# A change to a kernel

A Trainium2 kernel in Tile. Each change is traced through the code before it is run; then its result is given, and at the end why.

## The inputs

From the reference program:

~~~python
D_MODEL = 1024
BATCH = 1
SEQ = 2048
DEPTH = 2
N_EVEN = (DEPTH + 1) // 2
N_ODD = DEPTH // 2
NSA_HEADS = 8
NSA_KV_HEADS = 2
NSA_GROUP = NSA_HEADS // NSA_KV_HEADS
NSA_HEAD_DIM = 64
NSA_WIDTH = NSA_HEADS * NSA_HEAD_DIM
NSA_KV_WIDTH = NSA_KV_HEADS * NSA_HEAD_DIM
CMP_BLOCK = 32
CMP_STRIDE = 16
SLC_BLOCK = 64
SLC_TOPK = 8
WINDOW = 512
Q_BLOCK = 128
FORCE_BONUS = 1e4
NEG_INF = -1e30
SGU_GROUPS = 8
SGU_GROUP_DIM = 64
SGU_WIDTH = SGU_GROUPS * SGU_GROUP_DIM
SGU_CHUNK = 128
CONV_WIDTH = D_MODEL
CONV_KERNEL = 31
RMS_EPS = 1e-6
LN_EPS = 1e-5
EVEN_SPLIT_SIZES = (NSA_WIDTH, NSA_KV_WIDTH, NSA_KV_WIDTH, NSA_KV_WIDTH, NSA_KV_WIDTH,
                    NSA_KV_WIDTH, NSA_KV_WIDTH, 3 * NSA_HEADS, NSA_WIDTH,
                    SGU_WIDTH, SGU_WIDTH, SGU_WIDTH)
EVEN_IN_WIDTH = sum(EVEN_SPLIT_SIZES)
EVEN_MIX_WIDTH = NSA_WIDTH + SGU_WIDTH
kernel_name = "nsa_sgu_conformer_hybrid"
_first_inputs = setup_inputs
_narrow_inputs = setup_inputs
~~~

The reference program's inputs, by name, type and shape:

~~~text
x: float32 [1, 2048, 1024]
norm_pre: float32 [2, 1024]
norm_post: float32 [2, 1024]
even_w_in: float32 [1, 1024, 3352]
even_cmp_k_pe: float32 [1, 32, 64]
even_cmp_k_w1: float32 [1, 2048, 64]
even_cmp_k_w2: float32 [1, 64, 64]
even_cmp_v_pe: float32 [1, 32, 64]
even_cmp_v_w1: float32 [1, 2048, 64]
even_cmp_v_w2: float32 [1, 64, 64]
even_sgu_ln_g: float32 [1, 512]
even_sgu_ln_b: float32 [1, 512]
even_sgu_w: float32 [1, 8, 128, 128]
even_sgu_b: float32 [1, 8, 128]
even_w_out: float32 [1, 1024, 1024]
odd_w_in: float32 [1, 1024, 3072]
odd_dw_w: float32 [1, 31, 1024]
odd_dw_b: float32 [1, 1024]
odd_ln_g: float32 [1, 1024]
odd_ln_b: float32 [1, 1024]
odd_w_out: float32 [1, 1024, 1024]
~~~

## The kernel

This version passes the check below. Parts that the changes do not touch are left out, as marked.

~~~python
from contextlib import ExitStack
import concourse.bass as bass
import concourse.tile as tile
from concourse import mybir
from concourse.masks import make_identity
from concourse._compat import with_exitstack
F32 = mybir.dt.float32
F32R = mybir.dt.float32r
I32 = mybir.dt.int32
BF16 = mybir.dt.bfloat16
AF = mybir.ActivationFunctionType
ALU = mybir.AluOpType
AX = mybir.AxisListType
PSUM = bass.MemoryType.PSUM
DRAM = bass.MemoryType.DRAM
P = 128
S = 2048
D = 1024
KT = D // P
NT = S // P
HALF = 1024
NEG = -1e30
LOWEST = -3e38
PICKED = 1e30
TAPS = 31
RMS_EPS = 1e-6
# ... lines 27 to 32 stand in the diff
    def __getitem__(self, i):
        p, k, *rest = i
        return self.parts[k // 4][(p, k % 4, *rest)]
def merge(a, na, b, nb):
    ia = ib = 0
    while a is not None or b is not None:
        if b is None or (a is not None and ia * nb <= ib * na):
            if next(a, merge) is merge:
                a = None
            ia += 1
        else:
            if next(b, merge) is merge:
                b = None
            ib += 1
class Trunk:
    def __init__(self, ctx, tc, args):
        self.tc, self.nc, self.a, self.ctx = tc, tc.nc, args, ctx
        self.n = 0
        self.turns = 0
# ... lines 52 to 60 stand in the diff
    def split(self, hi, lo, src, hi_eng, lo_eng):
        if hi_eng is self.nc.scalar:
            self.nc.scalar.copy(hi, src)
        else:
            hi_eng.tensor_copy(hi, src)
        lo_eng.tensor_tensor(lo, src, hi.bitcast(F32), ALU.subtract)
    def rstd(self, pool, out, mean_sq, eps):
        v = self.nc.vector
        shape = list(out.shape)
        x = self.tile(pool, shape, F32, "rs_x", 2)
        i = self.tile(pool, shape, I32, "rs_i", 2)
        t = self.tile(pool, shape, F32, "rs_t", 2)
        v.tensor_scalar(x, mean_sq, eps, None, ALU.add)
        v.tensor_scalar(i, x.bitcast(I32), 1, None, ALU.logical_shift_right)
        v.tensor_scalar(out.bitcast(I32), i, -1, 0x5F3759DF, ALU.mult, ALU.add)
        v.tensor_scalar(x, x, -0.5, None, ALU.mult)
        for _ in range(3):
            v.tensor_tensor(t, out, out, ALU.mult)
            v.tensor_tensor(t, t, x, ALU.mult)
            v.scalar_tensor_tensor(out, t, 1.5, out, ALU.add, ALU.mult)
    def load_w(self, pool, pieces):
        nc = self.nc
        n = sum(p.shape[1] for p in pieces)
        raw = self.tile(pool, [P, KT, n], F32, "wraw", 1)
        o = 0
        for p in pieces:
            w = p.shape[1]
            nc.sync.dma_start(raw[:, :, o:o + w], p.rearrange("(k p) n -> p k n", p=P))
            o += w
        hi = self.tile(pool, [P, KT, n], F32R, "whi")
        lo = self.tile(pool, [P, KT, n], F32R, "wlo")
        self.split(hi, lo, raw, nc.scalar, nc.gpsimd)
        return hi, lo
    def dense_T(self, w, c0, hs):
# ... lines 95 to 97 left out
        for hhi, hlo in hs:
            o = self.tile(self.ps, [P, 512], F32, "A")
            for k in range(KT):
                wk = slice(c0, c0 + P)
                nc.tensor.matmul(o, whi[:, k, wk], hhi[:, k], start=(k == 0), stop=False)
                nc.tensor.matmul(o, whi[:, k, wk], hlo[:, k], start=False, stop=False)
                nc.tensor.matmul(o, wlo[:, k, wk], hhi[:, k], start=False, stop=(k == KT - 1))
            outs.append(o)
        return outs
    def dense_N(self, out, h, t0, w, c0, n):
# ... lines 108 to 110 left out
        for k in range(KT):
# ... lines 112 to 115 left out
            nc.tensor.matmul(out, hlo[:, k, t0:t0 + P], whi[:, k, c0:c0 + n],
                             start=False, stop=(k == KT - 1))
    def load_rows(self, pool, rows, tags=None, tag="xin", bufs=4):
        xs = []
        for j, r in enumerate(rows):
            if tags is None:
                x = self.tile(pool, [P, D], F32, tag, bufs)
            else:
                if j % 2 == 0:
                    pair = self.tile(pool, [P, 2, D], F32, tags[j // 2])
                x = pair[:, j % 2]
            self.nc.sync.dma_start(x, r)
            xs.append(x)
        return xs
    def normed_T(self, pool, xs, g, bufs, tags=("hhi", "hlo")):
        nc = self.nc
        n = 2 * KT // len(tags)
        parts = [self.tile(pool, [P, n, 512], F32R, t, bufs) for t in tags]
        hhi, hlo = parts if len(tags) == 2 else (Halves(parts[0:2]), Halves(parts[2:4]))
        ss = self.tile(pool, [P, 4], F32, "nss", 2)
        rs = self.tile(pool, [P, 4], F32, "nrs", 2)
        for j, x in enumerate(xs):
            junk = self.tile(pool, [P, D], BF16, "junk")
            nc.scalar.activation(junk, x, AF.Square, scale=1.0 / 32, accum_out=ss[:, j:j + 1])
        self.rstd(pool, rs, ss, RMS_EPS)
        for j, x in enumerate(xs):
            nc.vector.tensor_scalar(x, x, rs[:, j:j + 1], None, ALU.mult)
        for k in range(KT):
            pt = self.tile(self.ps, [P, 512], F32, "T", 2)
            for j in range(4):
                nc.tensor.transpose(pt[:, P * j:P * j + P], xs[j][:, P * k:P * k + P], self.ident)
            nc.scalar.activation(hhi[:, k], pt, AF.Copy, scale=g[:, k:k + 1])
            nc.vector.scalar_tensor_tensor(hlo[:, k], pt, g[:, k:k + 1], hhi[:, k].bitcast(F32),
                                           ALU.mult, ALU.subtract)
        return hhi, hlo
    def setup(self):
        nc, a = self.nc, self.a
        c = self.c = self.pool(self.ctx, "const")
        dr = self.dr = self.pool(self.ctx, "spill", 1, DRAM)
        self.q_d = dr.tile([2, 512, S], F32, name="q_d", tag="q_d")
        self.ksw_d = dr.tile([2, 256, S], F32, name="ksw_d", tag="ksw_d")
        self.vsw_d = dr.tile([S, 4, P], F32, name="vsw_d", tag="vsw_d")
        self.kvc_d = dr.tile([256, S], F32, name="kvc_d", tag="kvc_d")
        self.za_d = dr.tile([512, S], F32, name="za_d", tag="za_d")
        self.ab_d = dr.tile([D, S], F32, name="ab_d", tag="ab_d")
        self.x1_d = dr.tile([S, D], F32, name="x1_d", tag="x1_d")
# ... lines 162 to 169 left out
        self.gpre = c.tile([P, 2, KT], F32, name="gpre", tag="gpre")
    def load_gpre(self):
        for l in range(2):
            self.nc.sync.dma_start(self.gpre[:, l], self.a["norm_pre"][l].rearrange("(k p) -> p k", p=P))
    def setup_sgu(self, pool):
# ... lines 175 to 181 left out
        for q in range(2):
# ... lines 183 to 186 left out
            self.split(v(self.sw_hi), v(self.sw_lo), pt, nc.scalar, nc.vector)
# ... lines 188 to 193 left out
    def project(self, half):
        nc, a = self.nc, self.a
        W = a["even_w_in"][0]
# ... lines 197 to 201 left out
        wv = [self.load_w(self.wp, [col(C_V, 256)])]
# ... lines 203 to 205 left out
        hs = [self.normed_T(hp, x, self.gpre[:, 0], 2) for x in (x0, x1)]
        if half == 0:
            self.setup_sgu(hp)
        def plain_T(w, c0, dst):
            for c, o in enumerate(self.dense_T(w, c0, hs)):
# ... lines 211 to 213 left out
        def split_T(w, c0, dst, f, scale):
            for c, o in enumerate(self.dense_T(w, c0, hs)):
                hi = self.tile(hp, [P, 512], F32R, "sthi", 2)
                lo = self.tile(hp, [P, 512], F32R, "stlo", 2)
                s = slice(t0 + 512 * c, t0 + 512 * c + 512)
                nc.scalar.mul(hi, o, scale)
                nc.vector.scalar_tensor_tensor(lo, o, scale, hi.bitcast(F32), ALU.mult, ALU.subtract)
                nc.sync.dma_start(dst[0, f:f + P, s], hi.bitcast(F32))
                nc.sync.dma_start(dst[1, f:f + P, s], lo.bitcast(F32))
        gvs = [self.tile(hp, [P, 4, 512], F32, "gv", 2) for _ in range(2)]
        wv.append(self.load_w(self.wp, [col(C_V + 256, 256)]))
        for i, w in enumerate(wv):
            for t in range(8):
                o = self.tile(self.ps, [P, 512], F32, "A")
                self.dense_N(o[:, :256], hs[t // 4], P * (t % 4), w, 0, 256)
                nc.scalar.activation(gvs[t // 4][:, t % 4, 256 * i:256 * i + 256], o[:, :256],
                                     AF.Gelu_apprx_tanh)
        w = self.load_w(self.wp, [col(C_KC, 256)])
# ... lines 232 to 234 left out
        for c in range(2):
# ... lines 236 to 244 left out
            for t in range(4):
# ... lines 246 to 249 left out
                self.split(vhi[:, t], vlo[:, t], v, nc.scalar, nc.vector)
            halves.append((vhi, vlo))
            if c == 0:
                w = self.load_w(self.wp, [col(C_KS, P), col(C_KW, P)])
                for ty in range(2):
                    split_T(w, P * ty, self.ksw_d, P * ty, 1.0)
            for g in range(8):
                o = self.tile(self.ps, [P, 512], F32, "A")
                for n, (wt, vt) in enumerate(((self.sw_hi, vhi), (self.sw_hi, vlo), (self.sw_lo, vhi))):
# ... lines 259 to 263 left out
        w = self.load_w(self.wp, [col(C_VS, P), col(C_VW, P + 24)])
        for t in range(8):
            o = self.tile(self.ps, [P, 512], F32, "A")
            self.dense_N(o[:, :280], hs[t // 4], P * (t % 4), w, 0, 280)
            kt = half * 8 + t
            st = self.tile(hp, [P, 4, P], F32R, "vstage", 2)
            self.split(st[:, :, 0:64], st[:, :, 64:128], o[:, :256].rearrange("p (y d) -> p y d", d=64),
# ... lines 271 to 276 left out
        for i in range(2):
            w = self.load_w(self.wp, [col(C_Q + 256 * i, 256)])
# ... lines 279 to 281 left out
        for i in range(4):
            if i % 2 == 0:
                wu = self.load_w(self.wp, [col(C_U + P * i, 256)])
                wz = self.load_w(self.wp, [col(C_ZB + P * i, 256)])
            gu = []
            for c, o in enumerate(self.dense_T(wu, P * (i % 2), hs)):
                st = self.tile(hp, [P, 512], F32, "stage", 4)
                nc.scalar.activation(st, o, AF.Gelu_apprx_tanh)
                gu.append(st)
            for c, o in enumerate(self.dense_T(wz, P * (i % 2), hs)):
# ... lines 292 to 302 left out
                nc.sync.dma_start(self.ab_d[512 + P * i:512 + P * i + P, s:s + 512], st)
        for i in range(2):
            w = self.load_w(self.wp, [col(C_ZA + 256 * i, 256)])
            for j in range(2):
                f = 256 * i + P * j
                for c, o in enumerate(self.dense_T(w, P * j, hs)):
# ... lines 309 to 314 left out
    def compress(self, pool):
# ... lines 316 to 321 left out
        for ty, nm in enumerate(("k", "v")):
            w2 = self.tile(pool, [P, P], F32, "w2")
            nc.gpsimd.memset(w2, 0.0)
            pe = self.tile(pool, [P, 32], F32, "pe")
            for g in range(2):
                r = slice(64 * g, 64 * g + 64)
                nc.sync.dma_start(w2[r, r], a[f"even_cmp_{nm}_w2"][0])
                nc.sync.dma_start(pe[r, :], a[f"even_cmp_{nm}_pe"][0].rearrange("l d -> d l"))
            o = self.tile(self.ps, [P, 512], F32, "A")
            src = self.tile(pool, [P, S], F32, "vhi")
            nc.sync.dma_start(src, self.kvc_d[P * ty:P * ty + P, :])
            w1d = a[f"even_cmp_{nm}_w1"][0].rearrange("(l d) e -> d l e", d=64)
            for l in range(32):
                w1 = w1s[:, l // 8 % 2]
                if l % 8 == 0:
                    for g in range(2):
                        r = slice(64 * g, 64 * g + 64)
                        nc.sync.dma_start(w1[r, :, r], w1d[:, l:l + 8])
                blk = self.tile(pool, [P, P], F32, "blk", 3)
                nc.vector.tensor_scalar(blk[:, :nb], src[:, l:l + 16 * nb - 15:16], pe[:, l:l + 1], None, ALU.add)
                nc.tensor.matmul(o[:, :nb], w1[:, l % 8], blk[:, :nb], start=(l == 0), stop=(l == 31))
            hs = self.tile(pool, [P, P], F32, "hs")
# ... lines 344 to 346 left out
            nc.vector.tensor_tensor(hs[:, :nb], o[:, :nb], th[:, :nb], ALU.mult)
            o2 = self.tile(self.ps, [P, 512], F32, "A")
            if ty == 0:
                nc.tensor.matmul(o2[:, :nb], w2, hs[:, :nb], start=True, stop=True)
                for g in range(2):
                    r, q = slice(64 * g, 64 * g + 64), slice(64 - 64 * g, 128 - 64 * g)
# ... lines 353 to 355 left out
            else:
                nc.tensor.matmul(o2[:nb, :P], hs[:, :nb], w2, start=True, stop=True)
# ... lines 358 to 361 left out
    def attention_consts(self, c):
        nc = self.nc
        self.winm = c.tile([P, 640], F32, name="winm", tag="winm")
        nc.gpsimd.memset(self.winm, 0.0)
        nc.gpsimd.affine_select(out=self.winm[:, :P], in_=self.winm[:, :P], pattern=[[1, P]],
                                compare_op=ALU.is_gt, fill=NEG, base=0, channel_multiplier=-1)
        nc.gpsimd.affine_select(out=self.winm[:, 512:], in_=self.winm[:, 512:], pattern=[[-1, P]],
# ... lines 369 to 378 left out
        self.bonus = c.tile([P, NT, 32], F32, name="bonus", tag="bonus")
        nc.gpsimd.memset(self.bonus, 0.0)
        for u in range(2):
            r = slice(64 * u, 64 * u + 64)
            nc.gpsimd.affine_select(out=self.bonus[r], in_=self.bonus[r], pattern=[[2, NT], [-1, 32]],
                                    compare_op=ALU.is_ge, fill=NEG, base=u, channel_multiplier=0)
            flat = self.bonus[r].rearrange("p t j -> p (t j)")
            nc.gpsimd.memset(flat[:, 0::32], 1e4)
            nc.gpsimd.memset(flat[:, u::34], 1e4)
            nc.gpsimd.memset(flat[:, (u - 1) % 34::34], 1e4)
    def load_q(self, qt):
        nc, ap = self.nc, self.ap_
        hi = self.tile(ap, [P, 8, P], F32R, "qhi", 3)
        lo = self.tile(ap, [P, 4, P], F32R, "qlo", 3)
        src = self.q_d[:, :, P * qt:P * qt + P].rearrange("y (h d) t -> y d h t", d=64)
        for g in range(2):
            r = slice(64 * g, 64 * g + 64)
            nc.sync.dma_start(hi[r].bitcast(F32), src[0])
            nc.sync.dma_start(lo[r].bitcast(F32), src[1, :, 4 * g:4 * g + 4])
        return hi, lo
    def load_kv(self, c):
        nc = self.nc
        s = slice(512 * c, 512 * c + 512)
# ... lines 402 to 410 stand in the diff
        hi, lo = q
        rows = slice(64 * g, 64 * g + 64)
        nc.tensor.matmul(out, hi[:, 4 * g + r, :], K[:, g, ks], start=True, stop=False)
        nc.tensor.matmul(out, lo[rows, r, :], K[rows, g, ks], start=False, stop=True)
    def ttr(self, out, in0, mask, acc):
        self.nc.vector.tensor_tensor_reduce(out=out, in0=in0, in1=mask, scale=1.0, scalar=LOWEST,
                                            op0=ALU.add, op1=ALU.max, accum_out=acc)
    def stage_c(self, qt, g, q):
        nc, ap = self.nc, self.ap_
        Pc = self.tile(ap, [P, 4, P], F32, "Pc", 4)
        mx = self.tile(ap, [P, 4], F32, "cmx", 2)
        sm = self.tile(ap, [P, 4], F32, "csm", 2)
        o = self.tile(self.ps, [P, 4, P], F32, "A", 3)
        mask = self.cmpm[:, 120 - 8 * qt:248 - 8 * qt]
        for r in range(4):
            self.scores(o[:, r], q, g, r, self.Kc, slice(0, P))
        for r in range(4):
            self.ttr(Pc[:, r], o[:, r], mask, mx[:, r:r + 1])
        nc.vector.tensor_scalar(mx, mx, -1.0, None, ALU.mult)
        for r in range(4):
            nc.scalar.activation(Pc[:, r], Pc[:, r], AF.Exp, bias=mx[:, r:r + 1],
                                 accum_out=sm[:, r:r + 1])
        nc.vector.reciprocal(sm, sm)
        if qt == 0:
            nc.vector.tensor_scalar(sm, sm, self.rowok, None, ALU.mult)
        bm = None
        if qt >= 4:
# ... lines 438 to 454 left out
            nc.gpsimd.tensor_tensor(imp, imp, half[:, 1:33], ALU.add)
            nc.gpsimd.tensor_tensor(imp, imp, self.bonus[:, qt], ALU.add)
            nc.vector.max(top, imp)
            nc.vector.match_replace(out=imp, in_to_replace=top, in_values=imp, imm_value=PICKED)
            nc.vector.tensor_scalar(bm, imp, 1e29, NEG, ALU.is_lt, ALU.mult)
        for r in range(4):
            gt = self.gates[:, qt, 4 * g + r:4 * g + r + 1]
            nc.gpsimd.tensor_scalar(Pc[:, r], Pc[:, r], sm[:, r:r + 1], gt, ALU.mult, ALU.mult)
        return Pc, bm
    def stage_s(self, qt, g, pair, q, bm, out):
        nc, ap = self.nc, self.ap_
        mx = self.tile(ap, [P, 2, 2, 5], F32, "smx", 3)
        sm = self.tile(ap, [P, 2, 2], F32, "ssm", 3)
        nm = self.tile(ap, [P, 2, 2], F32, "nm", 3)
        nc.gpsimd.memset(mx, LOWEST)
        w0 = max(0, qt - 4) * P
        d0 = qt * P
        end = d0 + P
        Ps = [self.tile(ap, [P, S], F32, "Ps", 4) for _ in range(2)]
        Pw = [self.tile(ap, [P, 640], F32, "Pw", 4) for _ in range(2)]
        out.append((Ps, Pw))
# ... lines 476 to 494 stand in the diff
                        v = lambda t: t.rearrange("p (j k) -> p j k", k=64)
                        m = bm[:, s // 64:e2 // 64]
                        self.ttr(v(Ps[r][:, s:e2]), v(o[:, :e2 - s]),
                                 m[:, :, None].to_broadcast([P, (e2 - s) // 64, 64]),
                                 mx[:, r, 0, i:i + 1])
                    else:
                        self.ttr(Ps[r][:, s:e2], o[:, :e2 - s], self.winm[:, P:P + e2 - s],
                                 mx[:, r, 0, i:i + 1])
                    i += 1
                if e > d0:
                    self.ttr(Ps[r][:, d0:e], o[:, d0 - s:e - s], self.winm[:, 512:640],
                             mx[:, r, 0, i:i + 1])
                yield
            nc.vector.tensor_reduce(nm[:, r], mx[:, r], AX.X, ALU.max, negate=True)
            for b, (buf, n) in enumerate(((Ps[r], end), (Pw[r], end - w0))):
                nc.scalar.activation(buf[:, :n], buf[:, :n], AF.Exp, bias=nm[:, r, b:b + 1],
                                     accum_out=sm[:, r, b:b + 1])
            nc.vector.reciprocal(sm[:, r], sm[:, r])
            for b, (buf, n) in enumerate(((Ps[r], end), (Pw[r], end - w0))):
                gi = 8 * (b + 1) + 4 * g + h
                nc.gpsimd.tensor_scalar(buf[:, :n], buf[:, :n], sm[:, r, b:b + 1],
                                        self.gates[:, qt, gi:gi + 1], ALU.mult, ALU.mult)
            yield
    def stage_v(self, qt, g, pair, Pc, Ps, Pw):
        nc, ap = self.nc, self.ap_
# ... lines 520 to 528 stand in the diff
            n = 256 * len(two)
            pt = self.tile(self.ps, [P, 512], F32, "T", 4)
            for j, (ps, _) in enumerate(two):
                for r in range(2):
                    c = 256 * j + P * r
                    nc.tensor.transpose(pt[:, c:c + P], ps[r], self.ident)
            hi = self.tile(ap, [P, 512], F32R, "pth", 5)
            lo = self.tile(ap, [P, 512], F32R, "ptl", 5)
            self.turns += 1
            if self.turns % 5:
                self.split(hi[:, :n], lo[:, :n], pt[:, :n], nc.scalar, nc.vector)
            else:
                raw = self.tile(ap, [P, 512], F32, "ptr", 2)
                nc.scalar.copy(raw[:, :n], pt[:, :n])
                nc.scalar.copy(hi[:, :n], pt[:, :n])
                nc.gpsimd.tensor_tensor(lo[:, :n], raw[:, :n], hi[:, :n].bitcast(F32), ALU.subtract)
            return hi, lo
        LAG = 6
        ready = {}
        for i in range(0, len(items) + LAG, 2):
            if i < len(items):
                ready[i] = turn(i)
            i -= LAG
            if i >= 0:
                hi, lo = ready.pop(i)
                for j, (_, v) in enumerate(items[i:i + 2]):
                    c = slice(256 * j, 256 * j + 256)
                    nc.tensor.matmul(O, v, hi[:, c], start=(i + j == 0), stop=False)
                    nc.tensor.matmul(O, v, lo[:, c], start=False, stop=(i + j == len(items) - 1))
# ... lines 558 to 571 stand in the diff
                return
            qt, g, p = units[i]
            if p == 0:
                if g == 0:
                    while loaded[0] <= qt // 4:
                        self.load_kv(loaded[0])
                        loaded[0] += 1
                    q[qt] = self.load_q(qt)
                c[qt, g] = self.stage_c(qt, g, q[qt])
        front(0)
        front(2)
        prev = None
# ... lines 584 to 589 stand in the diff
            if prev is None:
                for _ in s:
                    pass
            else:
                pq = prev[0]
                n_v = (1 + pq + 1 + min(pq, 4) + 1 + 1) // 2 + 3
                merge(s, n_s, self.stage_v(*prev), n_v)
            prev = (qt, g, p, c[qt, g][0], *out[0])
        for _ in self.stage_v(*prev):
            pass
    def wout_pieces(self, W, raws, places, which=range(4), w=None):
        nc = self.nc
# ... lines 602 to 613 stand in the diff
        ys = []
        for n in range(2):
            y = self.tile(self.ps, [P, 512], F32, "A")
            for k in range(KT):
                wh, wl = (part[:, k % 4] for part in w[n, k // 4])
                nc.tensor.matmul(y, hhi[:, k], wh, start=(k == 0), stop=False)
                nc.tensor.matmul(y, hhi[:, k], wl, start=False, stop=False)
                nc.tensor.matmul(y, hlo[:, k], wh, start=False, stop=(k == KT - 1))
            ys.append(y)
            yield
        x = self.tile(pool, [P, D], F32, "x", 5)
        nc.sync.dma_start(x, resid)
        ss = self.tile(pool, [P, 2], F32, "oss", 2)
        rs = self.tile(pool, [P, 1], F32, "ors", 2)
        junk = self.tile(pool, [P, D], BF16, "junk")
        t = self.tile(pool, [P, D], F32, "yn")
        for n, y in enumerate(ys):
            nc.scalar.activation(junk[:, 512 * n:512 * n + 512], y, AF.Square, scale=scale / 32,
                                 accum_out=ss[:, n:n + 1])
        nc.vector.tensor_tensor(ss[:, 0:1], ss[:, 0:1], ss[:, 1:2], ALU.add)
        self.rstd(pool, rs, ss[:, 0:1], RMS_EPS)
        for n, y in enumerate(ys):
            c = slice(512 * n, 512 * n + 512)
            nc.vector.scalar_tensor_tensor(t[:, c], y, rs, gpost[:, c], ALU.mult, ALU.mult)
        nc.gpsimd.tensor_tensor(x, x, t, ALU.add)
        nc.sync.dma_start(write, x)
        yield x
    def load_gpost(self, l, scale):
        g = self.tile(self.lp, [P, D], F32, "gpost")
        self.nc.sync.dma_start(g, self.a["norm_post"][l:l + 1, :].to_broadcast([P, D]))
        if scale != 1.0:
            self.nc.vector.tensor_scalar(g, g, scale, None, ALU.mult)
        return g
    def chunk_tags(self, c):
# ... lines 648 to 676 stand in the diff
        m0 = half * P
        by_phase = lambda t, c: t[:, :, 64 * c:64 * c + 64].rearrange("q p m -> q m p")
        flat = lambda t: t.rearrange("q (m p) -> q m p", p=8)
        self.piece = getattr(self, "piece", 0)
        def load(pieces):
            i, self.piece = self.piece, self.piece + 1
            raw = self.tile(pool, [P, KT, 256], F32, "wraw")
            o = 0
            for p in pieces:
                w = p.shape[1]
                nc.sync.dma_start(raw[:, :, o:o + w], p.rearrange("(k p) n -> p k n", p=P))
                o += w
            where, tag = ((pool, "A"), (inner, "B"))[i % 2]
            hi = self.tile(where, [P, KT, 256], F32R, "whi" + tag)
            lo = self.tile(where, [P, KT, 256], F32R, "wlo" + tag)
            self.split(hi, lo, raw, nc.scalar, nc.gpsimd)
            return hi, lo
        def gated(k):
            w = load([W[:, i * D + P * k:i * D + P * k + P] for i in range(2)])
            yt = self.tile(pool, [P, 8, P], F32, "b4", 5)
            th = self.tile(pool, [P, 2, 512], F32, "b4", 5)
            for c, o in enumerate(self.dense_T(w, P, hs)):
                nc.scalar.activation(th[:, c], o, AF.Tanh, scale=0.5)
            for c, o in enumerate(self.dense_T(w, 0, hs)):
                nc.vector.scalar_tensor_tensor(by_phase(yt, c), flat(th[:, c]), 1.0, flat(o),
                                               ALU.add, ALU.mult)
            nc.sync.dma_start(self.y_d[P * k:P * k + P, :, m0:m0 + P], yt)
        def zgate(k):
            w = load([W[:, 2 * D + P * k:2 * D + P * k + 256]])
            st = [self.tile(pool, [P, 8, P], F32, "b4", 5) for _ in range(2)]
            for c in range(2):
                th = self.tile(pool, [P, 2, 512], F32, "b4", 5)
                for j in range(2):
                    o, = self.dense_T(w, P * j, hs[c:c + 1])
# ... lines 711 to 713 left out
                    yield
            for j in range(2):
                nc.sync.dma_start(self.z_d[P * (k + j):P * (k + j) + P, :, m0:m0 + P], st[j])
        for k in range(KT):
            gated(k)
            if conv and k:
                conv(k - 1)
        for k in range(0, KT, 2):
            yield from zgate(k)
    def load_hs(self):
        return [self.normed_T(self.lp, self.load_rows(self.lp, [self.x1_d[r:r + P, :] for r in range(s, s + 512, P)],
                                                      tag="x", bufs=5),
                              self.gpre[:, 1], 1, self.chunk_tags(c))
                for c, s in enumerate((HALF, HALF + 512))]
    def conv_setup(self, c):
# ... lines 729 to 736 left out
        dwr = self.tile(c, [P, KT, nq], F32, "dwr")
        for k in range(KT):
# ... lines 739 to 742 left out
    def conv_bias(self, pool, tmp):
        nc = self.nc
        b = self.tile(tmp, [P, KT], F32, "cb_in")
        nc.sync.dma_start(b, self.a["odd_dw_b"][0].rearrange("(k p) -> p k", p=P))
        out = self.tile(pool, [P, 8, KT], F32, "cb")
        o = self.tile(self.ps, [P, 512], F32, "A")
        for g in range(8):
            sel = self.tile(tmp, [P, 8, 16], F32, "cb_sel", 2)
            nc.vector.tensor_copy(sel, self.ident[:, None, 16 * g:16 * g + 16].to_broadcast([P, 8, 16]))
            nc.tensor.matmul(o[:, 8 * g:8 * g + 8], sel.rearrange("q p c -> q (p c)"), b, start=True, stop=True)
        nc.scalar.copy(out.rearrange("q g k -> q (g k)"), o[:, :64])
        self.cb = out
    def conv(self, pool, k):
# ... lines 756 to 763 left out
        self.split(wh, wl, wt, nc.vector, nc.vector)
# ... lines 765 to 768 left out
        raw = self.tile(pool, [P, 8, 260], F32, "yraw", 2)
        nc.gpsimd.memset(raw[:, :, 0:4], 0.0)
        for p in range(8):
            nc.sync.dma_start(raw[16 * p:16 * p + 16, :, 4:], by_row(self.y_d, p))
        hi = self.tile(pool, [P, 8, 260], F32R, "yhi")
        lo = self.tile(pool, [P, 8, 260], F32R, "ylo")
        for g2 in range(0, 8, 2):
            s2 = slice(g2, g2 + 2)
            self.split(hi[:, s2], lo[:, s2], raw[:, s2], nc.scalar, nc.vector)
            o = self.tile(self.ps, [P, 2, 256], F32, "A")
            for i in range(2):
# ... lines 780 to 785 left out
                for j in range(5):
                    s = slice(4 - j, 260 - j)
                    for w, y in ((ch, hi), (ch, lo), (cl, hi)):
                        nc.tensor.matmul(o[:, i], w[:, j], y[:, g, s], start=(n == 0), stop=(n == 14))
                        n += 1
                nc.scalar.activation(raw[:, g, 4:], o[:, i], AF.Identity, bias=self.cb[:, g, k:k + 1])
        for p in range(8):
            nc.sync.dma_start(by_row(self.yc_d, p), raw[16 * p:16 * p + 16, :, 4:])
    def layer1_consts(self):
        nc, a, pool = self.nc, self.a, self.lp
        cv = self.tile(pool, [P, 2, KT], F32, "cv")
        for i, nm in enumerate(("odd_ln_g", "odd_ln_b")):
            nc.sync.dma_start(cv[:, i], a[nm][0].rearrange("(k p) -> p k", p=P))
        self.hcv = self.tile(pool, [P, 2, KT], F32, "hcv")
# ... lines 800 to 805 left out
    def gated_norm(self, c, slots, hand):
        nc, pool = self.nc, self.lp
# ... lines 808 to 810 left out
        if c < 2:
            Y = [self.tile(pool, [P, 4, 256], F32, "x", 5) for _ in range(2)]
        else:
            y = self.tile(slots[0], [P, 8, 256], F32, slots[1])
            Y = [y[:, 0:4], y[:, 4:8]]
        h, p = c // 4, 2 * (c % 4)
        def load(dst, src, q):
            for i in range(4):
                r = P * (4 * q + i)
                nc.sync.dma_start(dst[:, i].rearrange("c (p m) -> c p m", p=2),
                                  src[r:r + P, p:p + 2, P * h:P * h + P])
# ... lines 822 to 828 left out
        for q in range(2):
            load(Y[q], self.yc_d, q)
        yield
# ... lines 832 to 835 left out
        yield
        sq = []
        for y in Y:
            v.tensor_tensor(y, y, wide(m), ALU.subtract)
            sq.append(b4())
            nc.scalar.activation(sq[-1], y, AF.Square)
        nc.gpsimd.tensor_tensor(sq[0], sq[0], sq[1], ALU.add)
        yield
        fold(sq[0])
        var = mean(sq[0])
        yield
        rs = self.tile(self.w2, [P, 256], F32, "lrs", 2)
# ... lines 848 to 850 left out
        yield
# ... lines 852 to 856 left out
        for q in range(2):
            load(zs[q], self.z_d, q)
        ts = []
        for q, y in enumerate(Y):
            v.tensor_tensor(y, y, wide(rs), ALU.mult)
            for i in range(4):
                k = 4 * q + i
                nc.scalar.activation(y[:, i], y[:, i], AF.Identity, scale=self.hcv[:, 0, k:k + 1],
                                     bias=self.hcv[:, 1, k:k + 1])
            ts.append(b4())
            nc.scalar.activation(ts[q], y, AF.Tanh)
        yield
        for y, t, z in zip(Y, ts, zs):
            v.scalar_tensor_tensor(y, t, 1.0, y, ALU.add, ALU.mult)
            nc.gpsimd.tensor_tensor(y, y, z, ALU.mult)
        yield
        hi, lo = (self.tile(pool, [P, KT, 256], F32R, f"h{2 * (c % 2) + i}") for i in range(2))
        for q, y in enumerate(Y):
            s = slice(4 * q, 4 * q + 4)
            self.split(hi[:, s], lo[:, s], y, nc.scalar, nc.gpsimd)
        hand[c] = hi, lo
        yield
    def out2(self, c, i, lhs, w, gpost):
        rows = lambda d: d.rearrange("(m p) d -> p m d", p=8)
        h, p = c // 4, 2 * (c % 4) + i
# ... lines 882 to 907 stand in the diff
            ln = [self.gated_norm(c, own[c], hand) for c in range(n)]
            places = [[(wp, f"w{i}h"), (wp, f"w{i}l")] for i in range(3)] + [[(lp, "whiA"), (lp, "wloA")]]
            zs = lambda: step(z)
            l = lambda c: c < n and step(ln[c])
            step(z, 4)
            l(0), zs(), l(0), zs(), l(0), l(1), l(1), zs()
            wout = lambda which, w=None: self.wout_pieces(self.a["odd_w_out"][0], [(lp, "wraw")] * 4, places, which, w)
            w = wout(range(3))
            l(0), l(1), zs(), l(0), l(1), zs(), l(0), l(1), zs(), l(0), l(1), zs()
            wout([3], w)
            gpost = self.load_gpost(1, 0.5)
            l(2), zs(), l(1), zs(), l(2), zs(), zs()
            l(0), l(2), l(2), l(3), l(3), l(4)
            for c in range(n):
                t = [self.out2(c, i, hand[c], w, gpost) for i in range(2)]
                step(t[0])
                l(c + 2)
                l(c + 1)
                l(c + 3)
                step(t[0])
                l(c + 2)
                step(t[0])
                step(t[1])
                l(c + 3)
                l(c + 2)
                step(t[1])
                l(c + 4)
                step(t[1])
                l(c + 5)
    def run(self):
        self.setup()
        mid = self.ctx.enter_context(ExitStack())
        c = self.pool(mid, "mid")
        self.Kc = c.tile([P, 2, P], F32R, name="Kc", tag="Kc")
        self.Vc = c.tile([P, 2, P], F32R, name="Vc", tag="Vc")
        self.gates = c.tile([P, NT, 24], F32, name="gates", tag="gates")
        with ExitStack() as ctx:
            self.ps = self.pool(ctx, "ps1", 4, PSUM)
            self.hp = self.pool(ctx, "hp")
            self.wp = self.pool(ctx, "wp", 2)
# ... lines 948 to 964 stand in the diff
        "odd_ln_b", "odd_w_out"]
@with_exitstack
def trunk_kernel(ctx: ExitStack, tc: tile.TileContext, args):
    Trunk(ctx, tc, args).run()
def kernel(**inputs):
    import numpy as np
    import concourse.bacc as bacc
    from concourse.bass_utils import run_bass_kernel_spmd
    nc = bacc.Bacc("TRN2", target_bir_lowering=False, num_devices=1)
    arrays, args = {}, {}
    for name in _INS:
        v = np.ascontiguousarray(inputs[name])
        arrays[f"in_{name}_dram"] = v
        args[name] = nc.dram_tensor(f"in_{name}_dram", v.shape, mybir.dt.from_np(v.dtype),
                                    kind="ExternalInput").ap()
    args["out"] = nc.dram_tensor("out_0_dram", (1, S, D), F32, kind="ExternalOutput").ap()
    with tile.TileContext(nc, schedule_with_timeline_sim=True) as tc:
        trunk_kernel(tc, args)
    r = run_bass_kernel_spmd(nc, [arrays], core_ids=[0])
    return r.results[0]["out_0_dram"]
~~~

## The check

Each version is built for the chip and then run in the instruction-level simulator with its race detector on. The run must end, and the outputs must be finite and agree with the reference within bounds. A version can fail by a data race, a semaphore race, a deadlock, NaN or inf, wrong values, a read of memory that it has not written, or a refusal by the build. The simulator fills memory that was never written with NaN and refuses most reads of bytes that still belong to an earlier tile. Tile gives a tile its slot at its first write; tiles of one tag take their slots in the order in which the code first writes them, while other ready work may be reordered; a deadlock over slots is found when the kernel is built.

## Change 1, to the kernel above

~~~diff
--- before.py
+++ after.py
@@ -27,6 +27,7 @@
 LN_EPS = 1e-5
 C_Q, C_KC, C_VC, C_KS, C_VS, C_KW, C_VW, C_G, C_ZA, C_U, C_V, C_ZB = (
     0, 512, 640, 768, 896, 1024, 1152, 1280, 1304, 1816, 2328, 2840)
+EARLY = 12
 class Halves:
     def __init__(self, parts):
         self.parts = parts
@@ -52,9 +53,11 @@
     def name(self, s):
         self.n += 1
         return f"{s}_{self.n}"
-    def pool(self, ctx, name, bufs=1, space=None):
+    def pool(self, ctx, name, bufs=1, space=None, side=None):
         kw = {} if space is None else {"space": space}
-        return ctx.enter_context(self.tc.tile_pool(name=name, bufs=bufs, **kw))
+        if side:
+            kw["side"] = side
+        return ctx.enter_context(self.tc.tile_pool(name=name, bufs=bufs, reuse_waits="tile", **kw))
     def tile(self, pool, shape, dt, tag, bufs=None):
         kw = {} if bufs is None else {"bufs": bufs}
         return pool.tile(shape, dt, name=self.name(tag), tag=tag, **kw)
@@ -402,9 +405,9 @@
         src = self.ksw_d[:, :, s].rearrange("x (y g d) t -> x g d y t", g=2, d=64)
         for g in range(2):
             r, q = slice(64 * g, 64 * g + 64), slice(64 - 64 * g, 128 - 64 * g)
-            nc.sync.dma_start(self.K[r, :, g, s].bitcast(F32), src[0, g])
-            nc.sync.dma_start(self.K[q, :, g, s].bitcast(F32), src[1, g])
-        nc.sync.dma_start(self.V[:, 4 * c:4 * c + 4].bitcast(F32),
+            nc.sync.dma_start(self.K[c][r, :, g].bitcast(F32), src[0, g])
+            nc.sync.dma_start(self.K[c][q, :, g].bitcast(F32), src[1, g])
+        nc.sync.dma_start(self.V[c].bitcast(F32),
                           self.vsw_d[s].rearrange("(k p) y d -> p k y d", p=P))
     def scores(self, out, q, g, r, K, ks):
         nc = self.nc
@@ -476,19 +479,19 @@
         for r in range(2):
             h = 2 * pair + r
             n = end - w0
-            step = n if n <= 512 else n // 2
-            for i, s in enumerate(range(w0, end, step)):
+            for i, c in enumerate(range(w0 // 512, qt // 4 + 1)):
+                s, e = max(w0, 512 * c), min(end, 512 * c + 512)
                 o = self.tile(self.ps, [P, 512], F32, "A", 3)
-                self.scores(o[:, :step], q, g, h, self.K[:, 1], slice(s, s + step))
+                self.scores(o[:, :e - s], q, g, h, self.K[c][:, 1], slice(s - 512 * c, e - 512 * c))
                 m0 = 640 - n + s - w0
-                self.ttr(Pw[r][:, s - w0:s - w0 + step], o[:, :step], self.winm[:, m0:m0 + step],
+                self.ttr(Pw[r][:, s - w0:e - w0], o[:, :e - s], self.winm[:, m0:m0 + e - s],
                          mx[:, r, 1, i:i + 1])
                 yield
             i = 0
             for s in range(0, end, 512):
                 e = min(s + 512, end)
                 o = self.tile(self.ps, [P, 512], F32, "A", 3)
-                self.scores(o[:, :e - s], q, g, h, self.K[:, 0], slice(s, e))
+                self.scores(o[:, :e - s], q, g, h, self.K[s // 512][:, 0], slice(0, e - s))
                 e2 = min(e, d0)
                 if e2 > s:
                     if qt >= 4:
@@ -520,9 +523,9 @@
         w0 = max(0, qt - 4)
         items = [([Pc[:, 2 * pair + r] for r in range(2)], self.Vc[:, g])]
         for k in range(w0, qt + 1):
-            items.append(([Pw[r][:, P * (k - w0):P * (k - w0) + P] for r in range(2)], self.V[:, k, 2 + g]))
+            items.append(([Pw[r][:, P * (k - w0):P * (k - w0) + P] for r in range(2)], self.V[k // 4][:, k % 4, 2 + g]))
         for k in range(qt + 1):
-            items.append(([Ps[r][:, P * k:P * k + P] for r in range(2)], self.V[:, k, g]))
+            items.append(([Ps[r][:, P * k:P * k + P] for r in range(2)], self.V[k // 4][:, k % 4, g]))
         O = self.tile(self.ps, [P, 256], F32, "O", 1)
         def turn(i):
             two = items[i:i + 2]
@@ -558,14 +561,21 @@
             yield
         f = 256 * g + P * pair
         hd = lambda t: t.rearrange("(h d) t -> d h t", d=64)
-        t = self.tile(ap, [64, 256], F32, "osum", 2)
+        late = (qt, g, pair) in self.units[-3:]
+        t = self.tile(self.w1p if late else ap, [64, 256], F32, "osum", 3 if late else 2)
         nc.scalar.copy(t, O[64:128, :])
         nc.vector.tensor_tensor(t, O[0:64, :], t, ALU.add)
-        nc.sync.dma_start(hd(self.ab_d[f:f + P, P * qt:P * qt + P]), t.rearrange("d (h t) -> d h t", t=P))
+        store = lambda: nc.sync.dma_start(hd(self.ab_d[f:f + P, P * qt:P * qt + P]),
+                                          t.rearrange("d (h t) -> d h t", t=P))
+        if late:
+            self.stores.append(store)
+        else:
+            store()
         yield
     def attention(self):
-        order = [*range(NT)]
+        order = [*range(1, NT, 2), *range(14, -1, -2)]
         units = [(qt, g, p) for qt in order for g in range(2) for p in range(2)]
+        self.units, self.stores = units, []
         q, c, loaded = {}, {}, [0]
         def front(i):
             if i >= len(units):
@@ -584,6 +594,10 @@
         for i, (qt, g, p) in enumerate(units):
             if p == 0:
                 front(i + 4)
+            if i == len(units) - EARLY:
+                early = self.wout_early()
+            if i >= len(units) - EARLY:
+                next(early, None)
             out = []
             n_s = 2 * (1 + (2 if qt >= 4 else 1) + (qt + 4) // 4)
             s = self.stage_s(qt, g, p, q[qt], c[qt, g][1], out)
@@ -602,12 +616,22 @@
         w = w if w else {}
         for i in which:
             n, h = divmod(i, 2)
-            raw = self.tile(*raws[i][:1], [P, 4, 512], F32, raws[i][1])
+            w[n, h] = [self.tile(pool, [P, 4, 512], F32R, tag) for pool, tag in places[i]]
+            pool, tag, *bufs = raws[i]
+            raw = self.tile(pool, [P, 4, 512], F32, tag, *bufs)
             nc.sync.dma_start(raw, W[512 * h:512 * h + 512, 512 * n:512 * n + 512]
                               .rearrange("(k p) n -> p k n", p=P))
-            w[n, h] = [self.tile(pool, [P, 4, 512], F32R, tag) for pool, tag in places[i]]
             self.split(*w[n, h], raw, nc.scalar, nc.gpsimd)
         return w
+    def wout_early(self):
+        nc = self.nc
+        self.w1 = {(0, h): [self.tile(self.w1p, [P, 4, 512], F32R, f"w{h}{p}") for p in "hl"] for h in range(2)}
+        for k in range(KT):
+            hi, lo = (t[:, k % 4] for t in self.w1[0, k // 4])
+            raw = self.tile(self.ap_, [P, 512], F32, "ptr", 2)
+            nc.sync.dma_start(raw, self.a["even_w_out"][0][P * k:P * k + P, 0:512])
+            self.split(hi, lo, raw, nc.scalar, nc.gpsimd)
+            yield
     def out_project(self, lhs, w, gpost, scale, resid, write):
         nc, pool = self.nc, self.lp
         hhi, hlo = lhs
@@ -648,29 +672,39 @@
         return [f"h{4 * c + i}" for i in range(4)]
     def out1(self, inner):
         nc, a, lp = self.nc, self.a, self.lp
-        w = self.wout_pieces(a["even_w_out"][0], [(lp, f"h{i}") for i in range(4, 8)],
-                             [[(inner, f"w{i}h"), (inner, f"w{i}l")] for i in range(4)])
-        gpost = self.load_gpost(0, 1.0)
-        hs, xs = [], []
-        for i in range(NT):
-            s = P * i
-            raw = self.tile(lp, [P, 12, P], F32, ("wraw", "whiA", "wloA")[(i + 2) % 3])
+        order = [5, 7, 6, 4, 1, 3, 2, 0, *range(8, NT)]
+        slots = ("wraw", "whiA", "wloA")
+        raws = {}
+        def load(n):
+            if n >= NT:
+                return
+            s = P * order[n]
+            raw = raws[n] = self.tile(lp, [P, 12, P], F32, slots[(n + 2) % 3])
             nc.sync.dma_start(raw[:, 0:8], self.ab_d[:, s:s + P].rearrange("(k p) t -> p k t", p=P))
             nc.sync.dma_start(raw[:, 8:12], self.za_d[:, s:s + P].rearrange("(k p) t -> p k t", p=P))
+        load(0)
+        load(1)
+        w = self.wout_pieces(a["even_w_out"][0], [(lp, f"h{i}") for i in range(4, 8)],
+                             [[(inner, f"w{i}h"), (inner, f"w{i}l")] for i in range(4)], (2, 3), self.w1)
+        for store in self.stores:
+            store()
+        gpost = self.load_gpost(0, 1.0)
+        hs, xs = {}, []
+        for n, i in enumerate(order):
+            s = P * i
+            load(n + 2)
+            raw = raws.pop(n)
             nc.vector.tensor_tensor(raw[:, 0:4], raw[:, 0:4], raw[:, 8:12], ALU.mult)
             lhs = [self.tile(lp, [P, KT, P], F32R, "b4", 5) for _ in range(2)]
             self.split(*lhs, raw[:, 0:8], nc.scalar, nc.vector)
-            if i in (4, 8):
-                tags = self.chunk_tags(len(hs))
-                norm = xs
-                xs = []
-            else:
-                norm = None
+            done = n in (4, 8)
+            if done:
+                first, norm, xs = min(i for i, _ in xs), [x for _, x in sorted(xs, key=lambda e: e[0])], []
             *_, x = self.out_project(lhs, w, gpost, 1.0, a["x"][0, s:s + P, :], self.x1_d[s:s + P, :])
-            xs.append(x)
-            if norm:
-                hs.append(self.normed_T(lp, norm, self.gpre[:, 1], 1, tags))
-        return hs
+            xs.append((i, x))
+            if done:
+                hs[first // 4] = self.normed_T(lp, norm, self.gpre[:, 1], 1, self.chunk_tags(first // 4))
+        return [hs[0], hs[1]]
     def layer1_in(self, inner, half, hs, conv=None):
         nc, a, pool = self.nc, self.a, self.lp
         W = a["odd_w_in"][0]
@@ -882,26 +916,27 @@
         tok = lambda d: rows(d)[p, P * h:P * h + P, :]
         ts = slice(P * i, P * i + P)
         return self.out_project([t[:, :, ts] for t in lhs], w, gpost, 0.5, tok(self.x1_d), tok(self.a["out"][0]))
-    def tail(self):
+    def tail(self, w1):
         with ExitStack() as ctx:
             self.ps = self.pool(ctx, "ps2", 6, PSUM)
             lp = self.lp = self.pool(ctx, "late")
             with ExitStack() as c1:
-                hs = self.out1(self.pool(c1, "o1"))
-            inner = self.pool(ctx, "l1")
+                hs = self.out1(self.pool(c1, "o1", side="right"))
+            w1.close()
+            inner = self.pool(ctx, "l1", side="right")
             self.layer1_consts()
             with ExitStack() as c2:
-                self.conv_bias(lp, self.pool(c2, "cbs"))
+                self.conv_bias(lp, self.pool(c2, "cbs", side="right"))
             for _ in self.layer1_in(inner, 0, hs):
                 pass
             c2 = ctx.enter_context(ExitStack())
-            cp = self.pool(c2, "conv")
+            cp = self.pool(c2, "conv", side="right")
             z = self.layer1_in(inner, 1, self.load_hs(), lambda k: self.conv(cp, k))
             step = lambda g, n=1: [next(g, None) for _ in range(n)]
             step(z, 2)
             self.conv(cp, KT - 1)
             c2.close()
-            wp = self.w2 = self.pool(ctx, "w2")
+            wp = self.w2 = self.pool(ctx, "w2", side="right")
             n = 8
             hand = {}
             own = [None] * 2 + [(lp, "wraw"), (inner, "whiB"), (inner, "wloB"), (lp, "h4"), (lp, "h5"), (lp, "wraw")]
@@ -948,17 +983,21 @@
             for half in range(2):
                 self.project(half)
             self.conv_setup(self.hp)
+        w1 = self.ctx.enter_context(ExitStack())
+        self.w1p = self.pool(w1, "w1", side="right")
         with ExitStack() as ctx:
             kv = self.pool(ctx, "kv")
-            self.K = kv.tile([P, 2, 2, S], F32R, name="K", tag="K")
-            self.V = kv.tile([P, NT, 4, P], F32R, name="V", tag="V")
+            self.K, self.V = {}, {}
+            for c in (3, 2, 0, 1):
+                self.K[c] = kv.tile([P, 2, 2, 512], F32R, name=f"K{c}", tag=f"K{c}")
+                self.V[c] = kv.tile([P, 4, 4, P], F32R, name=f"V{c}", tag=f"V{c}")
             with ExitStack() as c1:
                 self.ps = self.pool(c1, "psa", 4, PSUM)
                 self.ap_ = self.pool(c1, "attn")
                 self.attention_consts(self.ap_)
                 self.attention()
         mid.close()
-        self.tail()
+        self.tail(w1)
 _INS = ["x", "norm_pre", "norm_post", "even_w_in", "even_cmp_k_pe", "even_cmp_k_w1", "even_cmp_k_w2",
         "even_cmp_v_pe", "even_cmp_v_w1", "even_cmp_v_w2", "even_sgu_ln_g", "even_sgu_ln_b",
         "even_sgu_w", "even_sgu_b", "even_w_out", "odd_w_in", "odd_dw_w", "odd_dw_b", "odd_ln_g",
~~~

### Trace

1. Hunks in order.
- `EARLY = 12`.
- `pool` gains `side`, and `reuse_waits="tile"` for every pool.
- `load_kv` writes per-chunk tiles `K[c]` [P,2,2,512] and `V[c]` [P,4,4,P].
- `stage_s`: window pieces are cut at 512 boundaries; indices become chunk-local.
- `stage_v`: `V[k // 4][:, k % 4]`. The last three units take "osum" from `w1p` (3 slots) and defer their `ab_d` store.
- `attention`: order 1,3..15,14..0; `wout_early` is stepped over the last 12 units.
- `wout_pieces`: tile() calls swapped, optional bufs.
- `wout_early`: tags w0h, w0l, w1h, w1l in `w1p`; raw uses tag "ptr" of `ap_`.
- `out1`: new tile order, loads two ahead, pieces (2, 3) only, deferred stores, `hs` as a dict.
- `tail`: right-side pools, `w1.close()` after `out1`.
- `run`: pool "w1" opened before "kv".

2. K/V loading. Is a chunk read before `load_kv`? `while loaded[0] <= qt // 4` runs before `stage_c`. qt=1 loads chunk 0, qt=5 chunk 1, qt=9 chunk 2, qt=13 chunk 3. A unit reads chunks up to qt // 4 only. The even tiles come afterwards, with all four resident. Shapes: `K[c][r, :, g]` is [64,2,512], the same as `src[0, g]` (d, y, t). `V[c]` is [128,4,4,128], the same as the rearranged `vsw_d[s]`.

3. Window pieces, with m0 = 640 - n + s - w0.
- qt=0: w0=0, end=128, c=0, m0=512, slice 512:640.
- qt=3: n=512, one piece, m0=128, slice 128:640.
- qt=4: w0=0, end=640; (0,512) with m0=0, then (512,640) with m0=512, K[1] slice 0:128.
- qt=5: w0=128, end=768; (128,512) with m0=0, then (512,768) with m0=384..640.
- qt=15: w0=1408, end=2048; c=2 gives (1408,1536), K[2] slice 384:512; c=3 gives (1536,2048), m0=128..640.
There are at most two pieces, so i ≤ 1 fits `mx[..., 5]`. Each is at most 512 wide, one bank. The count 2 for qt ≥ 4 agrees with `n_s`. `Pw[:, :n]` is fully covered. The selected branch has s = 512c, so the local slice 0:e-s is right. For k=13, `V[3][:, 1]` is the old `V[:, 13]`.

4. Tile order and slot rotation. `front(i + 4)` keeps q for the current and the next qt, against "qhi" with 3 slots; each qt still holds four consecutive units. `Pc` has 4 slots: at unit i (g=0, p=0) the live ones are the previous g=1 (still in `stage_v`), the current g=0 and g=1, and the new g=0. That is four, independent of qt order. The qt == 0 and qt >= 4 branches key on qt, not on position.

5. `wout_early`. There are 64 units; the generator is created at i=52 and stepped at i=52..63, so k=0..7 finish at i=59. Step k loads rows 128k, columns 0:512 into `w1[0, k // 4][:, k % 4]`. `out_project` reads `w[n, k // 4]` at `part[:, k % 4]`, which matches for n=0. Can "ptr" deadlock? The raw tile is written by a sync DMA and read by a ScalarE copy and a GpSimd subtract, all traced at once. `turn` also uses its ptr tile and drops it straight away. Every reader precedes the next-but-one allocation in trace order, so no cycle forms. GpSimd touches SBUF only here.

6. Late "osum". `units[-3:]` are (0,0,1), (0,1,0), (0,1,1): three tiles in three slots, in a pool that closes only at `w1.close()`, after the stores. Tags w0h..w1l of `w1p` and w2h..w3l of `inner` sit in different pools. `wout_pieces` fills (1,0) and (1,1) into `self.w1`, so all four keys exist. The dict is non-empty, so `w if w else {}` keeps it.

7. Is `ab_d` for qt=0 read before the deferred stores? In trace order, load(0) reads tile 5 and load(1) tile 7, both stored in attention. The stores follow. Tile 0 is order[7], loaded by `load(n + 2)` at n=5, after the stores. The stores write rows f:f+128 for f=128, 256, 384, columns 0:128; rows 0:128 were stored in attention. The Trainium skill, "DMA: Bandwidth & Descriptors", says one queue does not order a DMA that reads what an earlier DMA wrote. The ordering comes from `ab_d` being a pool tile (`dr.tile`), whose read-after-write Tile tracks in trace order. Each lambda closes over `f`, `qt`, `t` of its own generator call, so no value goes stale.

8. Raw slots in `out1`, slot (n+2)%3, one buffer each. load(0) takes wloA, load(1) wraw; at n=0 load(2) takes whiA. At n=1 load(3) takes wloA, whose raw 0 was last read by the split at n=0, traced earlier. At n=13 load(15) takes wloA after raw 12. The raws of `wout_pieces` use h6 and h7, freed by their splits before the loop.

9. Norm groups. At n=4, xs holds tiles 5,7,6,4, so first=4, sorted 4..7, `hs[1]` with tags h4..h7. At n=8, xs holds 1,3,2,0, so `hs[0]` gets h0..h3. The generator `min(i for i, _ in xs)` has its own scope, and `s` was computed earlier. Tag "x" has 5 slots: four held plus the one of n=4. At n=5 the new x waits for a release by `normed_T`, traced before it. The in-place scaling of x follows the store of x through the tile's write-after-read. The return `[hs[0], hs[1]]` keeps token order.

10. Pool lifetimes. Left side: mid, kv, attn, then late after `mid.close()`. Right side: w1, o1; o1 closes, then w1, then l1 opens. Each side is last in, first out. How `side` and `reuse_waits` act is left open here, and no verdict rests on them.

11. Space. During attention the kv pool is unchanged: 4×(8+8) = 64 KiB. New is w1: 4×8 KiB plus 3×1 KiB = 35 KiB.
Visible attn tags in KiB: Ps 32, Pw 10, Pc 8, qhi 12, qlo 6, pth 10, ptl 10, ptr 4, winm 2.5, bonus 2, osum 2, which sum to 98.5. Mid adds 1+1+1.5 = 3.5. The total is 64+35+98.5+3.5 = 201 KiB, against about 208 KiB usable per the Trainium skill, "SBUF — State Buffer".
The rest of const and of `attention_consts` is left out. The identity (0.5 KiB), `cmpm` (about 1 KiB) and the small statistics tiles bring it near 204, so the exact total cannot be formed. In the tail, o1 shrinks from 64 to 32 KiB while w1 holds 35, a growth of 3 KiB.

12. Weighing. No printed line gives a certain fault. The possible one is space in attention or in `out1`, which would be a build refusal, but the visible sum stays under the limit. The riskiest new access is the read of `ab_d` columns 0:128 in load(7). It is closed by `for store in self.stores: store()`, traced before the loop. The forecast is a pass.

Verdict before the run: it passes the check (chance of passing: 66 in 100).

### Result

The version passed the check.

## Why change 1 passed

A near version read memory that it had not written, or went out of bounds:

~~~text
RuntimeError: Attempt to read data for sbuf tensor w1h_3386_16091 (id: 2138) accessed memory that's potentially conflicting with
  - wlo_138_1177 (line 63, id: 95)
  - wlo_581_4819 (line 63, id: 390)
  - wlo_596_4945 (line 63, id: 401)
~~~

From that version to this one:

~~~diff
--- before.py
+++ after.py
@@ -28,5 +28,5 @@
 C_Q, C_KC, C_VC, C_KS, C_VS, C_KW, C_VW, C_G, C_ZA, C_U, C_V, C_ZB = (
     0, 512, 640, 768, 896, 1024, 1152, 1280, 1304, 1816, 2328, 2840)
-EARLY = 6
+EARLY = 12
 class Halves:
     def __init__(self, parts):
~~~

The weak place is `wout_early`, a generator that nothing drains. Each `next(early, None)` runs one `k` and stops at `yield`, and no line after the loop finishes it. The rule comes from the code: `EARLY` must be at least `KT` = 8. With 64 units, `EARLY = 12` steps it at i = 52..63, so k = 0..7 are traced by i = 59 and four calls are spare.

With `EARLY = 6` it is stepped at i = 58..63, which gives k = 0..5 only. Then k = 6 and 7, slices `[:, 2]` and `[:, 3]` of w1h and w1l, are never written. `out1` adds only pieces `(2, 3)`, and `out_project` reads `part[:, k % 4] for part in w[n, k // 4]` for all eight k.

The message names `w1h_3386_16091`. It does not name the reader, which is likely `nc.tensor.matmul(y, hhi[:, k], wh, ...)` at n = 0, k = 6, where `wh` is read before `wl`. The `wlo` tiles listed come from `load_w`; pool "w1" likely took over their bytes after "wp" closed. On a chip those matmuls would use stale weights (not run).

The trace in hindsight. Step 5 decided it: it counted the generator's steps ("k=0..7 finish at i=59") and matched them to the read in `out_project`. 

Step 12 named the `ab_d` read in load(7) as the riskiest access; the near version broke at the step count of `wout_early` instead.

Step 11 rested on left-out lines and on a guess ("near 204"). Step 10 left `side` and `reuse_waits` open. The result settles these for the check: the build found space in attention and in `out1`, and the race detector reported nothing on the reused pools or the deferred stores.

To carry over. When a load is moved into a generator that is advanced by `next(..., None)` inside another loop, count the calls against the generator's trips and check whether anything drains it afterwards, since trips left over are slices that the later matmul reads unwritten.
